# A change to a kernel

A Trainium2 kernel in Tile. Each change is traced through the code before it is run; then its result is given, and at the end why.

## The inputs

From the reference program:

~~~python
D_MODEL = 1024
BATCH = 1
SEQ = 512
DEPTH = 2
N_A = DEPTH // 2
N_B = DEPTH - N_A
N_VRES = max(N_A - 1, 0)
HEAD_DIM = 64
N_HEADS = D_MODEL // HEAD_DIM
D_FF = 4 * D_MODEL
DECAY_LORA = 64
AAA_LORA = 64
MV_LORA = 32
GATE_LORA = 160
Q_BLOCK = 128
N_MOD = 6
NORM_EPS = 1e-6
GN_EPS = 64e-5
L2_EPS = 1e-12
CTX_LEN = 256
GRID_W = 64
N_MIXERS = 2
EXPAND = 2
D_INNER = EXPAND * D_MODEL
MLSTM_HEADS = 4
MLSTM_HEAD_DIM = D_INNER // MLSTM_HEADS
CHUNK = 64
CONV_K = 3
FOURIER_GROUPS = 8
FOURIER_GROUP_DIM = D_INNER // FOURIER_GROUPS
N_MLSTM_LAYERS = (DEPTH + 1) // 2
N_FOURIER_LAYERS = DEPTH // 2
LAST_MLSTM = ((DEPTH - 1) // N_MIXERS) * N_MIXERS
EPS = 1e-6
H = MLSTM_HEADS
DH = MLSTM_HEAD_DIM
_drawn_inputs = setup_inputs
def setup_inputs(seed=0):
    out = dict(first_inputs(seed))
    for name, value in second_inputs(seed + 1).items():
        if name != "x":
            out[name + "_2"] = value
    return out
def setup_inputs(seed=0):
    import zlib
    import numpy as np
    out = dict(_drawn_inputs(seed))
    spreads = {}
    factors = {'rw_w1': 8.0,
     'rw_w2': 8.0,
     'rw_kk': 3.925,
     'rw_ka': 3.745,
     'rw_lnw': 4.175,
     'rw_lnb': 6.234,
     'kv_norm_g': 8.0,
     'kv_mod_b': 8.0,
     'kv_kg': 8.0,
     'fx_qg': 8.0,
     'm_conv_b_2': 2.97,
     'm_b_i_2': 8.0}
    for name, (base, spread) in spreads.items():
        noise = np.random.default_rng([zlib.crc32(name.encode()), seed]).standard_normal(out[name].shape)
        drawn = base * np.exp(spread * noise) if base else spread * noise
        out[name] = __import__('jax').numpy.asarray(drawn.astype(out[name].dtype))
    for name, factor in factors.items():
        out[name] = (out[name] * factor).astype(out[name].dtype)
    return out
~~~

## The kernel

This version passes the check below. Parts that the changes do not touch are left out, as marked.

~~~python
from itertools import chain
from contextlib import ExitStack, contextmanager, nullcontext
import numpy as np
import concourse.bass as bass
import concourse.tile as tile
from concourse import mybir
F32 = mybir.dt.float32
F32R = mybir.dt.float32r
BF16 = mybir.dt.bfloat16
F16 = mybir.dt.float16
U8 = mybir.dt.uint8
AF = mybir.ActivationFunctionType
# ... lines 13 to 18 left out
T = 512
# ... lines 20 to 29 left out
    ident = np.eye(128, dtype=np.float32)
# ... lines 31 to 34 left out
    c128 = np.concatenate([ident, bd, strict, incl, neg_up, neg_up.T], 1)
# ... lines 36 to 50 left out
class Net:
    def __init__(self, tc, st, A):
        self.tc, self.nc, self.A, self.st = tc, tc.nc, A, st
        self.cp = st.enter_context(tc.tile_pool(name="const", bufs=1))
        self.wp = st.enter_context(tc.tile_pool(name="wts", bufs=2))
        self.dr = st.enter_context(tc.tile_pool(name="dram", bufs=1, space=DRAM))
        self._n = 0
        self.pools, self.slots, self.banks, self.tabled = [], {}, {}, 0
# ... lines 59 to 63 left out
    def phase(self, name, slots, banks, side=None):
        tc = self.tc
        with ExitStack() as st:
            pool = st.enter_context(tc.tile_pool(name=name, bufs=1, side=side, reuse_waits="tile"))
            mine = [(self.slots, t, (pool, n)) for t, n in slots.items()]
            if banks:
                pp = st.enter_context(tc.tile_pool(name=name + "_ps", bufs=1, space=PSUM, side=side, reuse_waits="tile"))
                mine += [(self.banks, t, (pp, n)) for t, n in banks.items()]
            self.pools.append(pool)
            for where, t, e in mine:
                where.setdefault(t, []).append(e)
            yield
            self.pools.remove(pool)
            for where, t, e in mine:
                where[t].remove(e)
# ... lines 79 to 84 left out
        before = users(self.tabled)
# ... lines 86 to 94 left out
    def slot(self, shape=(128, 512), dt=F32, tag="a"):
        tag = self.alias.get(tag, tag)
        pool, n = self.slots[tag][-1]
        return pool.tile(list(shape), dt, tag=tag, name=tag, bufs=n)
    def fixed(self, shape, dt=F32, name="fix"):
        self._n += 1
        return self.pools[-1].tile(list(shape), dt, name=f"{name}{self._n}", bufs=1)
    def act(self, w, dt=F32):
        return self.slot((128, w), dt, tag="c" if w < 512 and self.slots.get("c") else "a")
    def bank(self, shape=(128, 512), dt=F32, tag="p"):
        pool, n = self.banks[tag][-1]
        return pool.tile(list(shape), dt, tag=tag, name=tag, bufs=n)
    def const(self, shape, dt=F32, name=None):
        self._n += 1
        return self.cp.tile(list(shape), dt, name=f"{name or 'k'}{self._n}")
    def token(self, n):
        return self.cp.tile([128, n], F32, tag="token", name="token", bufs=12)
    def small(self, shape, dt=F32, tag="s", bufs=4):
        pool, n = (self.slots.get(tag) or [(self.pools[-1], bufs)])[-1]
        return pool.tile(list(shape), dt, tag=tag, name=tag, bufs=n)
    def split(self, src, w=512):
        nc = self.nc
        h, l = self.act(w, F32R), self.act(w, F32R)
        nc.scalar.copy(h, src)
        nc.vector.tensor_tensor(l, src, h.bitcast(F32), op=ALU.subtract)
        return h, l
    def split_into(self, h, l, src):
        nc = self.nc
        nc.scalar.copy(h, src)
        nc.vector.tensor_tensor(l, src, h.bitcast(F32), op=ALU.subtract)
        return h, l
    def mm3(self, out, a, b, start, stop):
        mm = self.nc.tensor.matmul
        mm(out, a[0], b[0], start=start, stop=False)
        mm(out, a[0], b[1], start=False, stop=False)
        mm(out, a[1], b[0], start=False, stop=stop)
    def weights(self, src, nk, nn):
        nc = self.nc
        s = self.wp.tile([128, nk, nn], F32, tag="ws", name="ws", bufs=3)
        nc.sync.dma_start(s, src.rearrange("(k p) n -> p k n", p=128))
        h = self.wp.tile([128, nk, nn], F32R, tag="wh", name="wh")
        l = self.wp.tile([128, nk, nn], F32R, tag="wl", name="wl")
        i = nc.scalar.copy(h, s)
        k = nc.vector.tensor_tensor(l, s, h.bitcast(F32), op=ALU.subtract)
        if self.hold:
            self.after(i.ins, self.hold[0].ins.name)
            self.after(k.ins, self.hold[1].ins.name)
            self.hold = None
        return h, l
    def after(self, i, name):
        self.tc.add_manual_dep(i, name, mybir.DependencyInfo(mybir.DependencyClass.NoSync, mybir.DependencyReason.DATA), reason="order")
    def linear_halves(self, pairs, src, cols, evac, steps, whole=False, tags=("p",), w=None):
        nk, (c0, c1) = len(pairs), cols
        nj = (c1 - c0) // 128
        wh, wl = w or self.weights(src[:, c0:c1], nk, c1 - c0)
# ... lines 150 to 164 left out
    def linear(self, groups, src, cols, evac, nn=2048, late=False, then=lambda: None):
        nk = len(groups[0][0])
# ... lines 167 to 178 left out
        for c0 in range(n0, n1, nn):
# ... lines 180 to 183 left out
            for _, w in groups:
                half = None
                for j in range(nj):
                    if w <= 256 and nj <= 2:
                        half = self.bank((128, 2, 256)) if half is None else half
# ... lines 189 to 191 left out
            for k0 in range(0, nk, kstep):
                fetch()
                wh, wl = ahead.pop(0)
                cut = kstep - 2 if c0 == n0 and late else kstep
                for ks in (range(cut), range(cut, kstep)):
                    for j in range(nj):
                        m = min(128, cn - j * 128)
                        sl = slice(j * 128, j * 128 + m)
# ... lines 200 to 207 left out
    def flush(self):
        post, self.post = self.post, []
        for f in post:
            f()
    def linear_tok(self, pairs, src, cols, ntt, evac, between=iter(())):
        nk = len(pairs)
        for c0 in range(cols[0], cols[1], 256):
            wh, wl = self.weights(src[:, c0:c0 + 256], nk, 256)
            for tt in range(ntt):
                p = self.bank((128, 256))
                sl = slice(tt * 128, tt * 128 + 128)
                for k in range(nk):
                    xh, xl = pairs[k]
                    self.mm3(p, (xh[:, sl], xl[:, sl]), (wh[:, k], wl[:, k]), start=(k == 0), stop=(k == nk - 1))
                evac(tt, (c0 - cols[0]) // 256, p)
            next(between, None)
# ... lines 224 to 230 stand in the diff
        self.ones = self.one_row[:, 0:128]
        self.zero8 = self.const([128, 8], name="zero")
        nc.gpsimd.memset(self.zero8, 0.0)
        self.eps = {}
        for n, e in ((1e-6, 1e-6), (64e-5, 64e-5), ("ln", float(10.0 * np.log(2.0)))):
# ... lines 236 to 249 stand in the diff
        nc.vector.tensor_copy(self.lev, lv)
        self.neg16 = self.const([128, 2, 128], BF16, name="neg")
        nc.vector.tensor_copy(self.neg16, c[:, 4:6])
        self.id_bf = self.const([128, 128], BF16, name="idb")
        nc.vector.tensor_copy(self.id_bf, self.ident)
        self.id_h4 = self.const([128, 4, 128], F16, name="idh4")
        nc.vector.tensor_copy(self.id_h4, self.ident.unsqueeze(1).to_broadcast([128, 4, 128]))
        self.id_h = self.id_h4[:, 0]
        self.sel = self.const([32, 40], name="sel")
# ... lines 259 to 263 left out
        self.quads = self.const([128, 32], name="quads")
        nc.vector.tensor_tensor(self.quads, c[:, 0, 0:32], c[:, 0, 32:64], op=ALU.add)
        for k in (64, 96):
# ... lines 267 to 319 stand in the diff
    def PW(self, name, j, n):
        cols = self.pcol[name][j:j + n]
        out, i = [], 0
        while i < n:
            k = i
            while k + 1 < n and cols[k + 1][0] is cols[i][0]:
                k += 1
            out.append((i, k - i + 1, cols[i][0][:, cols[i][1]:cols[k][1] + 1]))
            i = k + 1
        return out
    def silu_cols(self):
        nc = self.nc
        self.ca = {}
# ... lines 333 to 337 left out
    def matvec(self, src, bias, outs):
        nc = self.nc
        acc = [self.slot((128, 1024), tag="ma") for _ in outs]
# ... lines 341 to 343 left out
        for k in range(0, 8, step):
            s = self.slot((128, 1, 1024), tag="mb") if own else self.stage([128, 2, 1024])
            nc.sync.dma_start(s, src[k * 128:(k + step) * 128].rearrange("(k p) n -> p k n", p=128))
            for i in range(step):
                for (cn, _), a in zip(outs, acc):
                    cc = self.ca[cn][:, k + i:k + i + 1]
# ... lines 350 to 358 left out
        for a in acc:
            t = self.slot((128, 1024), tag="mb") if own else self.stage([128, 1024])
            nc.vector.transpose(t, a)
            r = self.small([128, 8, 4], tag="mr", bufs=2)
# ... lines 363 to 365 left out
        for (cn, dst), r in zip(outs, rs):
            p = self.bank((128, 8), tag=self.bgbank)
            for q in range(4):
                nc.tensor.matmul(p[32 * q:32 * q + 32], self.quads, r[:, :, q], start=True, stop=True)
# ... lines 370 to 403 stand in the diff
            outs = []
            for cn, name in names:
                t = self.const([128, 8], name="v")
                outs.append((cn, t))
            yield from self.matvec(src[:, i * 1024:i * 1024 + 1024], (bias, bi * 8), outs)
            for (_, name), (_, t) in zip(names, outs):
                if add:
                    self.add1(t)
                self.vec[name] = t
            yield
# ... lines 414 to 432 left out
        for _ in range(self.bg_on):
# ... lines 434 to 436 left out
        while name not in self.vec:
# ... lines 438 to 453 left out
        nc.scalar.activation(y, x, AF.Ln, scale=ln_scale)
        nc.scalar.activation(y, y, AF.Exp, scale=-0.5, bias=bias)
# ... lines 456 to 490 left out
        nc.scalar.activation(y, p, AF.Ln, scale=1.0 / 1024, bias=self.eps[1e-6])
        nc.vector.tensor_scalar(x, p, 1.0 / 1024, 1e-6, op0=ALU.mult, op1=ALU.add)
        nc.scalar.activation(y, y, AF.Exp, scale=-0.5)
# ... lines 494 to 496 left out
    def second_half(self, apply, at=((0, 0, 4),)):
        R = self.ss[0][:, 2]
# ... lines 499 to 505 left out
    def rstd_of(self, p, n):
        nc = self.nc
        x, r, t = (self.token(p.shape[-1]) for _ in range(3))
        nc.scalar.activation(r, p, AF.Ln, scale=1.0 / n, bias=self.eps[1e-6])
        nc.vector.tensor_scalar(x, p, 1.0 / n, 1e-6, op0=ALU.mult, op1=ALU.add)
        nc.scalar.activation(r, r, AF.Exp, scale=-0.5)
        self.newton(r, x, t)
        return r
    def spread(self, r, w=512, tag="p"):
        return self.over_ones(self.diag(r, w), w, tag)
    def diag(self, r, w):
        ntt = w // 128
# ... lines 518 to 523 left out
        R = self.bank((128, w), tag=tag)
        self.nc.tensor.matmul(R, self.ones, dg, start=True, stop=True)
        return R
    def rstd(self, xs, w=512):
        nc = self.nc
        n = len(xs)
        ntt = w // 128
        acc = None
        for k, x in enumerate(xs):
            sq = self.act(w)
            nc.scalar.activation(sq, x, AF.Square)
            if acc is None:
                acc = sq
            else:
                a2 = self.act(w)
                (nc.vector if k >= n - 2 else nc.gpsimd).tensor_tensor(a2, acc, sq, op=ALU.add)
                acc = a2
        p = self.bank((128, ntt))
        for tt in range(ntt):
            nc.tensor.matmul(p[:, tt:tt + 1], acc[:, tt * 128:tt * 128 + 128], self.ones[:, 0:1], start=True, stop=True)
        return self.spread(self.rstd_of(p, 128 * n), w)
    def add_to(self, xs, j, p, gt, norm=True, hf=None):
# ... lines 546 to 551 left out
    def add_linear(self, xs, gt, pairs, src, tags=("p",)):
        nk = len(pairs)
# ... lines 554 to 557 left out
        self.linear_halves(pairs, src, (n, 1024), lambda j, hf, p: self.add_to(xs, n // 128 + j, p, gt, True, hf),
                           self.first_half((1, 0, 4) if nk == 8 else (1, 1, 0)), tags=tags, w=w[0])
    def modulated(self, pairs, xs, R, A, sh, ts=slice(0, 512)):
        nc = self.nc
        us = {}
        for j in range(len(xs) + 2):
            if j < len(xs):
                u = us[j] = self.act(ts.stop - ts.start)
                nc.vector.scalar_tensor_tensor(u, xs[j][:, ts], A[:, j:j + 1], R, op0=ALU.mult, op1=ALU.mult)
            j -= 2
            if j >= 0:
                h, l = (t[:, ts] for t in pairs[j])
# ... lines 570 to 592 stand in the diff
            o = self.wp.tile([128, 1024], F32, tag="ws", name="ws", bufs=3)
            for half in range(2):
                p = self.bank()
                for q in range(4):
                    nc.tensor.transpose(p[:, q * 128:q * 128 + 128], xs[half * 4 + q][:, tt * 128:tt * 128 + 128], self.ident)
                (nc.scalar.copy if half else nc.vector.tensor_copy)(o[:, half * 512:half * 512 + 512], p)
            nc.sync.dma_start(dst[tt * 128:(tt + 1) * 128], o)
    def mlp(self, xs, A, sh, gt, up, down, last, hook):
        nc = self.nc
        hs = [(self.slot(dt=F32R), self.slot(dt=F32R)) for _ in range(8)]
        steps = self.second_half(lambda R, ts: self.modulated(hs, xs, R, A, sh, ts))
        for q in range(4):
# ... lines 605 to 621 left out
            else:
                self.linear([(hid, 512)], src, (0, 1024), lambda j, pp: self.add_to(xs, j, pp[0], gt, q == 3 and last), late=True)
    def dram(self, shape, name):
        return self.dr.tile(list(shape), F32, name=name)
    def reload(self, ap, shape=(128, 512)):
        t = self.slot(shape)
        self.nc.sync.dma_start(t, ap)
        return t
    def save(self, ap, t):
# ... lines 631 to 722 stand in the diff
            cs = self.slot(tag="h")
            nc.vector.tensor_tensor_scan(cs, self.seg, sg, 0.0, op0=ALU.mult, op1=ALU.add)
            cs4 = cs.rearrange("p (c h t) -> p c h t", c=4, h=2)
            mid = self.small([128, 4], tag="mid", bufs=8)
            nc.gpsimd.tensor_copy(mid, cs4[:, :, 0, 63])
# ... lines 728 to 734 stand in the diff
        with self.table():
            for c0 in range(0, 8, 2):
                ks = {}
                cols = (c0 * 128, c0 * 128 + 256)
                def ev_k(j, pp):
                    a, cs, mid = rate[c0 + j], cum[c0 + j], mids[c0 + j]
                    j += c0
                    s1, k = self.slot(), self.slot()
                    nc.scalar.activation(s1, pp[0], AF.Square, scale=self.P("rw_kk", j))
                    nc.scalar.copy(k, pp[0])
                    ex = self.slot((128, 4, 129), tag="ex")
# ... lines 746 to 762 left out
                    nc.vector.scalar_tensor_tensor(s1, k, self.P("rw_kk", j), y, op0=ALU.mult, op1=ALU.mult)
# ... lines 764 to 787 left out
        nc, d, src = self.nc, self.rwd, self.A["rw_wo"][0]
# ... lines 789 to 798 left out
        def evac(c0, pp):
            for q in range(2):
                self.add_to(xs, c0 // 128 + q, pp[q], gt)
        early = []
        for c0 in (0, 256):
# ... lines 804 to 808 left out
        for _, w, pp in early:
            products(w, pp, [6])
        for _ in tail:
            pass
        ys[7] = self.split(self.y7)
        for c0, w, pp in early:
# ... lines 815 to 888 left out
        for n, src in zip(("bt", "kt"), t["src"]):
# ... lines 890 to 898 left out
        mm = nc.tensor.matmul
# ... lines 900 to 910 left out
        mm(p, self.bd, rk, start=True, stop=True)
# ... lines 912 to 929 left out
        mm(p, self.bd, ys, start=True, stop=True)
        y0 = self.slot(tag="f")
        nc.vector.scalar_tensor_tensor(y0, p, -1.0 / 64, ys, op0=ALU.mult, op1=ALU.add)
        sq = self.slot(tag="f")
# ... lines 934 to 936 left out
        mm(p, self.bd, sq, start=True, stop=True)
        rs = sq
        nc.scalar.activation(rs, p, AF.Ln, scale=1.0 / 64, bias=self.eps[64e-5])
        nc.scalar.activation(rs, rs, AF.Exp, scale=-0.5)
        yield
        nc.vector.scalar_tensor_tensor(y0, y0, self.P("rw_lnw", j), rs, op0=ALU.mult, op1=ALU.mult)
        nc.vector.scalar_tensor_tensor(y0, y0, self.P("rw_lnb", j), vf, op0=ALU.add, op1=ALU.add)
# ... lines 944 to 950 left out
        mm = nc.tensor.matmul
        ar = t["ar"][q]
        v, bt, kt, gsc, GT, Hs, QT, yl = (t[n] for n in ("v", "bt", "kt", "gsc", "GT", "Hs", "QT", "yl"))
        def bank(shape, dt=F32):
            return self.bank(shape, dt, tag="q")
        cs = slice(2 * q, 2 * q + 2)
        Bm, Km = self.slot((128, 2, 2, 2, 128), tag=f"B{st}"), self.slot((128, 2, 2, 2, 128), tag="K")
        for src, mat in zip(t["src"], (Bm, Km)):
# ... lines 959 to 968 left out
        rhs, low = self.slot((128, 2, 2, 128), tag=f"x{st}"), self.slot((128, 2, 2, 128), F32R, tag=f"x{st}")
# ... lines 970 to 1002 left out
        nc.vector.tensor_tensor(f(low), f(rhs), f(p1), op=ALU.add)
# ... lines 1004 to 1029 left out
        mm = nc.tensor.matmul
        Z = self.Z[st]
        if st in self.fresh:
# ... lines 1033 to 1104 left out
        nc, A, d = self.nc, self.A, self.fd
# ... lines 1106 to 1144 left out
        def ev_v(tt, c, p):
            t = self.slot((128, 256))
            (nc.scalar.copy if tt % 2 else nc.vector.tensor_copy)(t, p)
            self.save(d["fv"][tt, :, c * 256:c * 256 + 256], t)
# ... lines 1149 to 1153 left out
    def fox_attend(self, hm, out):
        nc, d = self.nc, self.fd
        mm = nc.tensor.matmul
# ... lines 1157 to 1171 left out
        def weights(j):
            s = self.stage([128, 8, 128])
            nc.sync.dma_start(s, self.A["fx_wqg"][0][:, 1024 + j * 128:1152 + j * 128].rearrange("(k p) n -> p k n", p=128))
            h, l = (self.wp.tile([128, 8, 128], F32R, tag=t, name=t) for t in ("wh", "wl"))
            nc.scalar.copy(h, s)
            nc.gpsimd.tensor_tensor(l, s, h.bitcast(F32), op=ALU.subtract)
            gates[j] = h, l, self.bank(tag="g")
# ... lines 1179 to 1189 left out
        def scores(h):
# ... lines 1191 to 1203 left out
            P = heads[h] = self.slot((128, 1280), tag="P")
# ... lines 1205 to 1228 left out
        def turn(h):
            P = heads[h]
# ... lines 1231 to 1239 left out
        def mix(h):
            j, e = h // 2, h % 2
            r = slice(64 * e, 64 * e + 64)
            vh, vl = pairs[j][3:]
            th, tl = heads.pop(h)
            op = self.bank(tag="o")
            for sb in range(4):
                c = slice(rev[sb], rev[sb + 1])
                for i, (a, b) in enumerate(((vh, th), (vh, tl), (vl, th))):
                    mm(op[0:64, sb * 128:], a[:, sb, r], b[:, c], start=(sb == 0 and i == 0), stop=(sb == 3 and i == 2))
            nc.vector.scalar_tensor_tensor(out[j][r], gates[j][r], 1.0, op[0:64], op0=ALU.add, op1=ALU.mult)
# ... lines 1251 to 1274 left out
        xs, acc = [], None
# ... lines 1276 to 1299 left out
        R = self.over_ones(dg, 256)
# ... lines 1301 to 1306 left out
        r1 = self.rstd_of(self.sums(), 1024)
        p = self.sums(which=1)
        x, r2, t, r12 = (self.token(4) for _ in range(4))
        nc.vector.tensor_tensor(x, r1, r1, op=ALU.mult)
        nc.vector.scalar_tensor_tensor(x, p, 1.0 / 1024, x, op0=ALU.mult, op1=ALU.mult)
        nc.scalar.activation(r2, x, AF.Ln, bias=self.eps[1e-6])
        nc.vector.tensor_scalar(x, x, 1e-6, None, op0=ALU.add)
        nc.scalar.activation(r2, r2, AF.Exp, scale=-0.5)
        self.newton(r2, x, t)
        nc.vector.tensor_tensor(r12, r1, r2, op=ALU.mult)
# ... lines 1317 to 1350 left out
        nc, A = self.nc, self.A
# ... lines 1352 to 1355 left out
        src = A["m_w_in_2"][0]
        w = [self.weights(src[:, c:c + 256], 8, 256) for c in (0, 256)]
        pc = [self.bank((128, 2, 256)) for _ in range(2)]
# ... lines 1359 to 1420 left out
                    nc.vector.scalar_tensor_tensor(xs[j], xs[j], self.P("final_g", j), R, op0=ALU.mult, op1=ALU.mult)
# ... lines 1422 to 1434 left out
        nc, A = self.nc, self.A
# ... lines 1436 to 1446 left out
        mm = self.nc.tensor.matmul
# ... lines 1448 to 1454 left out
        nc, A, d = self.nc, self.A, self.md
        mm = nc.tensor.matmul
        ks = 512.0 ** -0.5
# ... lines 1458 to 1515 left out
            nc.vector.scalar_tensor_tensor(u, u, self.P("m_ln_w_2", f), z, op0=ALU.mult, op1=ALU.mult)
            nc.vector.scalar_tensor_tensor(v, v, self.P("m_skip_2", f), z, op0=ALU.mult, op1=ALU.mult)
# ... lines 1518 to 1521 left out
        nc, A = self.nc, self.A
# ... lines 1523 to 1744 left out
    def fourier(self, xs, mA, msh, gt):
# ... lines 1746 to 1748 left out
        with self.phase("fo", {"z": 5}, {}):
# ... lines 1750 to 1790 left out
            with self.phase("fb", {"u": 4, "b": 2, "f": 2, "y": 12}, {"p": 8}):
                self.sstag = "z"
                for half in range(4):
                    ys = []
                    for g in (2 * half, 2 * half + 1):
# ... lines 1796 to 1802 left out
                        for k in range(2):
                            a, b = self.bank((128, 258)), self.bank((128, 256))
                            for o, c0, n0, n1 in ((a, 0, 0, 258), (b, 256, 256, 512)):
                                ks = slice(c0 + k * 128, c0 + k * 128 + 128)
# ... lines 1807 to 1823 left out
    def residual(self):
        cm = self.tc.tile_pool(name="res", bufs=1, reuse_waits="tile")
# ... lines 1826 to 1831 left out
    def layer_mlp(self, xs, l, upto, last=True, hook=lambda: None):
        with self.phase("mlp", {"a": 51 if l == 0 else 46}, {"p": 8}):
            with self.table():
                self.mlp(xs, self.gain(f"norm_mlp_g{l}", self.need(f"sc2{l}")), self.need(f"sh2{l}"), self.need(f"gt2{l}"),
                         self.A["mlp_up"][l], self.A["mlp_down"][l], last, hook)
                if last == "twice":
                    r = self.stats_twice()
            self.settle(upto)
        return r if last == "twice" else None
    def run(self):
        nc, A = self.nc, self.A
        self.bg, self.vec = self.vectors(), {}
# ... lines 1844 to 1872 stand in the diff
                tail = self.rwkv_core()
            xs, cm = self.residual()
            for j in range(8):
                self.save(xs[j], xd[j])
            with self.phase("f2", {"a": 24}, {"p": 7}):
# ... lines 1878 to 1880 left out
        with self.phase("bg", {"ma": 2, "mb": 2, "mr": 2}, {}, "right"):
            self.bg_on, self.bg_upto, self.bg_wait = 3, "gt21", 3
            self.layer_mlp(xs, 0, "gt21")
        kg, mg = self.gain("kv_norm_g", self.need("kvsc")), self.gain("norm_mix_g1", self.need("sc11"))
# ... lines 1885 to 1888 left out
        def hook():
            self.settle("ag1")
            bg.__exit__(None, None, None)
            mx.__enter__()
            self.gate_weights()
            self.side = self.context(A["ctx_2"][0], self.gain("norm_g_20", v["ascc"]), v["ashc"], hc)
        bg.__enter__()
        self.bg_on, self.bg_upto, self.bg_wait = 3, "ag1", 3
        r1, r12 = self.layer_mlp(xs, 1, "ag1", "twice", hook)
# ... lines 1898 to 1905 left out
        G = self.gain("norm_g_20", v["asc0"])
# ... lines 1907 to 1935 left out
~~~

## The check

Each version is built for the chip and then run in the instruction-level simulator with its race detector on. The run must end, and the outputs must be finite and agree with the reference within bounds. A version can fail by a data race, a semaphore race, a deadlock, NaN or inf, wrong values, a read of memory that it has not written, or a refusal by the build. The simulator fills memory that was never written with NaN and refuses most reads of bytes that still belong to an earlier tile. Tile gives a tile its slot at its first write; tiles of one tag take their slots in the order in which the code first writes them, while other ready work may be reordered; a deadlock over slots is found when the kernel is built.

## Change 1, to the kernel above

~~~diff
--- before.py
+++ after.py
@@ -224,7 +224,8 @@
     def setup(self):
         nc, A = self.nc, self.A
         c = self.c128 = self.const([128, 6, 128], name="c128")
-        nc.sync.dma_start(c, A["k_c128"].rearrange("p (a b) -> p a b", b=128))
+        flat = c.rearrange("p a b -> p (a b)")
+        nc.sync.dma_start(flat[:, 0:128], A["k_c128"][:, 0:128])
         self.ident, self.bd, self.tri = c[:, 0], c[:, 1], c[:, 2:4]
         self.one_row = self.const([128, 768], name="ones")
         nc.gpsimd.memset(self.one_row, 1.0)
@@ -236,14 +237,14 @@
             t = self.eps[n] = self.const([128, 1], name="eps")
             nc.gpsimd.memset(t, e)
         self.pcol = {}
-        self.params(("c", "c_2", "c_ctx_2", "norm_mix_g0", "mod_b0"))
-    def late_setup(self):
+    def late_constants(self):
         nc, A, c = self.nc, self.A, self.c128
-        mus = tuple(f"mu{i}" for i in range(6))
-        self.params(mus + ("rw_a0", "rw_w0", "rw_kk", "rw_ka", "rw_rk", "rw_lnw", "rw_lnb"))
+        nc.sync.dma_start(c.rearrange("p a b -> p (a b)")[:, 128:], A["k_c128"][:, 128:])
         self.seg = self.fixed([128, 512])
         nc.gpsimd.memset(self.seg, 1.0)
         nc.gpsimd.memset(self.seg.rearrange("p (a b) -> p a b", b=64)[:, :, 0:1], 0.0)
+    def late_setup(self):
+        nc, A, c = self.nc, self.A, self.c128
         lv = self.stage((128, 8, 128))
         nc.sync.dma_start(lv.rearrange("p a b -> p (a b)"), A["k_levels"])
         self.lev = self.const([128, 8, 128], U8, name="lev")
@@ -267,53 +268,48 @@
             nc.vector.tensor_tensor(self.quads, self.quads, c[:, 0, k:k + 32], op=ALU.add)
         self.nid = self.const([8, 8], name="nid")
         nc.vector.tensor_scalar(self.nid, c[:8, 0, 0:8], -1.0, None, op0=ALU.mult)
-        rest = ["norm_mix_g1", "mod_b1", "b_ada_20", "b_ada_21", "kv_mod_b", "norm_mlp_g0", "norm_mlp_g1", "norm_g_20", "norm_g_21",
-                "kv_norm_g", "final_g", "norm_f_2", "kv_kg", "fx_qg", "m_conv_b_2", "m_ln_w_2", "m_skip_2"]
-        self.params(rest + [f"conv{y}{x}" for y in range(3) for x in range(3)])
-    def param_rows(self, n):
-        A = self.A
-        if n.startswith("mu"):
-            ap = A["rw_mu"][0, int(n[2:])]
-        elif n.startswith("conv"):
-            ap = A["m_conv_w_2"][0, int(n[4]), int(n[5]), 0]
-        elif n == "rw_rk":
-            ap = A[n][0].rearrange("h n -> (h n)")
-        elif n in A:
-            ap = A[n][0] if len(A[n].shape) == 2 else A[n]
-        else:
-            ap = A[n[:-1]][int(n[-1])]
-        return ap.rearrange("(a b) -> a b", b=128)
-    def params(self, names):
+    def param_groups(self):
+        def all_of(n, rows, parts):
+            return [(n, 0, rows, parts)]
+        def two(n, k):
+            return all_of(n, 2 * k, [(f"{n}0", k), (f"{n}1", k)])
+        def one(n, k):
+            return all_of(n, k, [(n, k)])
+        conv = [(f"conv{y}{x}", 16) for y in range(3) for x in range(3)]
+        return [
+            one("c", 8) + one("c_2", 8) + one("c_ctx_2", 8) + two("norm_mix_g", 8) + [("mod_b", 0, 48, [("mod_b0", 48)])]
+            + [p for n in ("rw_a0", "rw_w0", "rw_kk", "rw_ka", "rw_rk") for p in one(n, 8)],
+            all_of("rw_mu", 48, [(f"mu{i}", 8) for i in range(6)]) + one("rw_lnw", 8) + one("rw_lnb", 8) + two("b_ada_2", 24) + one("kv_mod_b", 16),
+            [("mod_b", 48, 48, [("mod_b1", 48)])] + two("norm_mlp_g", 8) + two("norm_g_2", 8)
+            + [p for n in ("kv_norm_g", "final_g", "norm_f_2", "kv_kg", "fx_qg") for p in one(n, 8 if n[-2:] != "kg" and n[-2:] != "qg" else 1)],
+            [("m_conv_w_2", 0, 128, conv[:8])],
+            [("m_conv_w_2", 128, 16, conv[8:])] + [p for n in ("m_conv_b_2", "m_ln_w_2", "m_skip_2") for p in one(n, 16)],
+        ]
+    def load_params(self, group, tag="a"):
         nc, A = self.nc, self.A
-        cur, used, dst = None, 0, None
-        def flush():
-            p = self.bank((128, used))
-            nc.tensor.transpose(p, cur[:used], self.ident[:used, :used])
-            nc.vector.tensor_copy(dst[:, :used], p)
-        for name in names:
-            ap = None if name in ("kv_kg", "fx_qg") else self.param_rows(name)
-            n = 1 if ap is None else ap.shape[0]
-            done = 0
-            cols = []
-            while done < n:
-                if cur is None:
-                    cur, used, dst = self.slot((128, 128)), 0, self.const([128, 128], name="pc")
-                m = min(n - done, 128 - used)
-                if ap is None:
-                    for e in range(2):
-                        src = A[name][0] if name == "fx_qg" else A[name]
-                        nc.sync.dma_start(cur[used:used + 1, e * 64:e * 64 + 64], src.rearrange("(a b) -> a b", a=1))
-                else:
-                    nc.sync.dma_start(cur[used:used + m], ap[done:done + m])
-                cols += [(dst, used + q) for q in range(m)]
-                done += m
-                used += m
-                if used == 128:
-                    flush()
-                    cur = None
-            self.pcol[name] = cols
-        if cur is not None:
-            flush()
+        t, r = self.slot((128, 128), tag=tag), 0
+        for n, r0, rows, _ in group:
+            ap = A[n]
+            if n in ("kv_kg", "fx_qg"):
+                ap = ap.rearrange("(a b) -> a b", a=1) if n == "kv_kg" else ap
+                for e in range(2):
+                    nc.sync.dma_start(t[r:r + 1, e * 64:e * 64 + 64], ap)
+            else:
+                names = "abcdef"[:len(ap.shape)]
+                flat = ap if len(names) == 1 else ap.rearrange(" ".join(names) + " -> (" + " ".join(names) + ")")
+                nc.sync.dma_start(t[r:r + rows], flat.rearrange("(r q) -> r q", q=128)[r0:r0 + rows])
+            r += rows
+        return t, r, group
+    def turn_params(self, t, used, group):
+        nc = self.nc
+        p, dst = self.bank((128, used)), self.const([128, 128], name="pc")
+        nc.tensor.transpose(p, t[:used], self.ident[:used, :used])
+        nc.vector.tensor_copy(dst[:, :used], p)
+        r = 0
+        for _, _, _, parts in group:
+            for name, rows in parts:
+                self.pcol[name] = [(dst, r + q) for q in range(rows)]
+                r += rows
     def P(self, name, j=0):
         t, q = self.pcol[name][j]
         return t[:, q:q + 1]
@@ -370,34 +366,48 @@
             for o, m, ap in self.PW(bias[0], bias[1], 8):
                 nc.vector.tensor_tensor(dst[:, o:o + m], p[:, o:o + m], ap, op=ALU.add)
         self.midway = False
-    def first_vectors(self):
+    def first_loads(self, hook):
         nc, A = self.nc, self.A
-        acc = self.slot(), self.slot()
+        w = {}
+        tags = ["m"] * 16 + ["n"] * 8 + ["h"] * 8
+        for k in range(8):
+            for col in (1, 0):
+                for half in range(2):
+                    t = w[k, col, half] = self.slot(tag=tags[len(w)])
+                    c0 = col * 1024 + half * 512
+                    nc.sync.dma_start(t, A["mod_w"][0, k * 128:(k + 1) * 128, c0:c0 + 512])
+            hook(k)
+        return w
+    def first_vectors(self, w, on_pe, spread):
+        nc = self.nc
+        acc = {(col, half): self.slot() for col in (1, 0) for half in range(2)}
         sh, sc = self.const([128, 8], name="v"), self.const([128, 8], name="v")
-        p = self.bank((128, 8))
-        nc.tensor.matmul(p, self.ident, self.zero8, start=True, stop=False)
-        for k in range(0, 8, 2):
-            for col in (0, 1):
-                s = self.stage([128, 2, 1024])
-                nc.sync.dma_start(s, A["mod_w"][0, k * 128:(k + 2) * 128, col * 1024:(col + 1) * 1024].rearrange("(k p) n -> p k n", p=128))
-                for i in range(2):
-                    cc = self.ca["c"][:, k + i:k + i + 1]
-                    if col == 0:
-                        for j in range(8):
-                            nc.tensor.matmul(p[:, j:j + 1], s[:, i, j * 128:j * 128 + 128], cc, start=False, stop=(k + i == 7 and j == 7))
-                        continue
-                    for a, w in zip(acc, (s[:, i, 0:512], s[:, i, 512:1024])):
-                        if k + i == 0:
-                            nc.vector.tensor_scalar(a, w, cc, None, op0=ALU.mult)
-                        else:
-                            nc.vector.scalar_tensor_tensor(a, w, cc, a, op0=ALU.mult, op1=ALU.add)
-        q = self.bank((128, 8))
-        for j in range(8):
-            nc.tensor.matmul(q[:, j:j + 1], acc[j // 4][:, j % 4 * 128:j % 4 * 128 + 128], self.ones[:, 0:1], start=True, stop=True)
-        for ps, dst, b in ((p, sh, 0), (q, sc, 8)):
-            for o, m, ap in self.PW("mod_b0", b, 8):
+        p, q = self.bank((128, 8)), self.bank((128, 8))
+        for ps in (p, q):
+            nc.tensor.matmul(ps, self.ident, self.zero8, start=True, stop=False)
+        begun = set()
+        for k in range(8):
+            cc = self.ca["c"][:, k:k + 1]
+            for col in (1, 0):
+                if col == 0 and k in on_pe:
+                    for j in range(8):
+                        nc.tensor.matmul(p[:, j:j + 1], w[k, 0, j // 4][:, j % 4 * 128:j % 4 * 128 + 128], cc, start=False, stop=False)
+                    continue
+                for half in range(2):
+                    a = acc[col, half]
+                    if (col, half) in begun:
+                        nc.vector.scalar_tensor_tensor(a, w[k, col, half], cc, a, op0=ALU.mult, op1=ALU.add)
+                    else:
+                        nc.vector.tensor_scalar(a, w[k, col, half], cc, None, op0=ALU.mult)
+                        begun.add((col, half))
+            if k == 1:
+                R = spread()
+        for col, ps, dst in ((1, q, sc), (0, p, sh)):
+            for j in range(8):
+                nc.tensor.matmul(ps[:, j:j + 1], acc[col, j // 4][:, j % 4 * 128:j % 4 * 128 + 128], self.ones[:, 0:1], start=False, stop=(j == 7))
+            for o, m, ap in self.PW("mod_b0", col * 8, 8):
                 nc.vector.tensor_tensor(dst[:, o:o + m], ps[:, o:o + m], ap, op=ALU.add)
-        return sc, sh
+        return sc, sh, R
     def vectors(self):
         A = self.A
         def one(src, i, bias, bi, names, add=False):
@@ -570,23 +580,33 @@
                 i = nc.scalar.activation(h, us[j], AF.Identity, bias=sh[:, j:j + 1])
                 k = nc.vector.scalar_tensor_tensor(l, us[j], sh[:, j:j + 1], h.bitcast(F32), op0=ALU.add, op1=ALU.subtract)
         self.latest = i, k
-    def load_tok(self, src, n, tag=None):
-        nc = self.nc
-        ntt = n // 128
+    def load_tok(self, src):
         st = []
-        for a in range(0, ntt, 2):
-            s = self.wp.tile([128, 2, 1024], F32, tag="ws", name="ws", bufs=3)
-            nc.sync.dma_start(s, src[a * 128:(a + 2) * 128].rearrange("(t p) f -> p t f", p=128))
-            st.append(s)
-        xs = []
+        for a in range(0, 4, 2):
+            s = self.stage([128, 2, 1024])
+            for t in range(2):
+                self.nc.sync.dma_start(s[:, t], src[(a + t) * 128:(a + t + 1) * 128])
+            st += [s[:, 0], s[:, 1]]
+        return st
+    def turn_tok(self, st, tag):
+        nc = self.nc
+        xs, sq = [], []
         for j in range(8):
-            p = self.bank((128, n))
-            for tt in range(ntt):
-                nc.tensor.transpose(p[:, tt * 128:tt * 128 + 128], st[tt // 2][:, tt % 2, j * 128:j * 128 + 128], self.ident)
-            x = self.act(n) if tag is None else self.slot((128, n), tag=tag)
+            p = self.bank()
+            for tt in range(4):
+                nc.tensor.transpose(p[:, tt * 128:tt * 128 + 128], st[tt][:, j * 128:j * 128 + 128], self.ident)
+            x = self.slot(tag=tag)
             (nc.vector.tensor_copy if j % 2 else nc.scalar.copy)(x, p)
             xs.append(x)
-        return xs
+            t = self.slot()
+            nc.scalar.activation(t, x, AF.Square)
+            sq.append(t)
+        p = self.bank((128, 4))
+        nc.tensor.matmul(p, self.ident, self.zero8[:, :4], start=True, stop=False)
+        for j in range(8):
+            for tt in range(4):
+                nc.tensor.matmul(p[:, tt:tt + 1], sq[j][:, tt * 128:tt * 128 + 128], self.ones[:, 0:1], start=False, stop=(j == 7))
+        return xs, p
     def store_tok(self, xs, dst, tts):
         nc = self.nc
         for tt in tts:
@@ -631,92 +651,99 @@
         self.nc.sync.dma_start(ap, t)
     def stage(self, shape, dt=F32):
         return self.wp.tile(list(shape), dt, tag="ws", name="ws", bufs=3)
-    def pad_weights(self, pieces, nk, n):
-        nc = self.nc
-        h, l = self.wp.tile([128, nk, n], F32R, tag="wh", name="wh"), self.wp.tile([128, nk, n], F32R, tag="wl", name="wl")
+    def packed(self, pieces, nk, n, rest=None):
+        nc = self.nc
+        h = self.wp.tile([128, nk, n], F32R, tag="wh", name="wh")
         s = self.stage([128, nk, n])
-        nc.gpsimd.memset(s, 0.0)
-        for r0, r1, k0, k1, c0, c1, ap in pieces:
-            nc.sync.dma_start(s[r0:r1, k0:k1, c0:c1], ap)
-        nc.scalar.copy(h, s)
-        nc.vector.tensor_tensor(l, s, h.bitcast(F32), op=ALU.subtract)
+        top = 0
+        for r0, r1, c0, c1, ap in pieces:
+            nc.sync.dma_start(s[r0:r1, :, c0:c1], ap)
+            top = max(top, r1)
+        nc.scalar.copy(h[:top], s[:top])
+        if rest:
+            nc.vector.tensor_tensor(h[rest], s[rest], h[rest].bitcast(F32), op=ALU.subtract)
+            return h
+        l = self.wp.tile([128, nk, n], F32R, tag="wl", name="wl")
+        nc.vector.tensor_tensor(l[:top], s[:top], h[:top].bitcast(F32), op=ALU.subtract)
         return h, l
-    def small_linear(self, pieces, act, evac):
-        wts = [self.pad_weights(p, 1, 1024) for p in pieces]
-        for j in range(8):
-            p = self.bank()
-            for i, (wh, wl) in enumerate(wts):
-                sl = slice(j * 128, j * 128 + 128)
-                self.mm3(p, (wh[:, 0, sl], wl[:, 0, sl]), act[i], start=(i == 0), stop=(i == len(wts) - 1))
-            evac(j, p)
-    def rwkv_front(self, hs, xx):
+    def value_weights(self, c):
+        return self.weights(self.A["rw_wv"][0][:, c * 256:c * 256 + 256], 8, 256)
+    def rwkv_front(self, hs, xx, begin, w0):
         nc, A = self.nc, self.A
         mm = nc.tensor.matmul
         S = (8, 128, 512)
         d = self.rwd = {n: self.dram(S, n) for n in ("ta", "tb", "tk", "tr", "rk", "gg", "yy")}
         d["gs"] = self.dram((8, 128, 4), "gs")
         d["vv"] = self.dram((4, 128, 1024), "vv")
-        def mix1(m, j):
+        def mix1(m, j, tag):
             u = self.slot()
             if j % 2 or m == 3:
                 nc.vector.scalar_tensor_tensor(u, xx[j], self.P(f"mu{m}", j), hs[j], op0=ALU.mult, op1=ALU.add)
             else:
                 nc.scalar.activation(u, xx[j], AF.Copy, scale=self.P(f"mu{m}", j))
                 nc.gpsimd.tensor_tensor(u, u, hs[j], op=ALU.add)
-            return self.split_into(self.slot(dt=F32R, tag="m"), self.slot(dt=F32R, tag="m"), u)
-        def mix(m):
-            return [mix1(m, j) for j in range(8)]
+            h, l = self.slot(dt=F32R, tag=tag), self.slot(dt=F32R, tag=tag)
+            nc.scalar.copy(h, u)
+            return h, l, u
+        def mix(m, tag):
+            out = []
+            for j in range(9):
+                if j:
+                    h, l, u = out[j - 1]
+                    nc.vector.tensor_tensor(l, u, h.bitcast(F32), op=ALU.subtract)
+                if j < 8:
+                    if m == 3:
+                        begin(j)
+                    out.append(mix1(m, j, tag))
+            return [t[:2] for t in out]
         def kp(ap):
             return ap.rearrange("(k p) n -> p k n", p=128)
         def c4(t):
             return t.rearrange("p (c t) -> p c t", c=4)
-        def ev_v(tt, c, p):
-            t = self.slot((128, 256))
-            (nc.scalar.copy if tt % 2 else nc.vector.tensor_copy)(t, p)
-            self.save(d["vv"][tt, :, c * 256:c * 256 + 256], t)
-        out = {}
-        def lora():
-            wh, wl = self.pad_weights([(0, 128, 0, 8, 0, 64, kp(A["rw_w1"][0])), (0, 128, 0, 8, 192, 256, kp(A["rw_a1"][0]))], 8, 256)
-            pl = self.bank()
-            for m in range(2):
-                sl = slice(m * 128, m * 128 + 128)
-                for k in range(8):
-                    self.mm3(pl, (wh[:, k, sl], wl[:, k, sl]), mix1(1 if m == 0 else 4, k), start=(m == 0 and k == 0), stop=(m == 1 and k == 7))
-                if m == 0:
-                    yield
-            la = self.slot()
-            nc.scalar.activation(la[0:64], pl[0:64], AF.Tanh)
-            nc.scalar.copy(la[64:128], pl[64:128])
-            out["la"] = self.split(la)
-            yield
-            wh, wl = self.pad_weights([(0, 128, 0, 8, 0, 160, kp(A["rw_g1"][0]))], 8, 256)
-            ps = [self.bank(), self.bank()]
+        wv = self.value_weights
+        def value(c, w, ps, ks, tts):
+            for k in ks:
+                for tt in tts:
+                    sl = slice(tt * 128, tt * 128 + 128)
+                    self.mm3(ps[tt], (mv[k][0][:, sl], mv[k][1][:, sl]), (w[0][:, k], w[1][:, k]), start=(k == 0), stop=(k == 7))
+            if ks[-1] < 7:
+                return
+            for tt in tts:
+                t = self.slot((128, 256))
+                (nc.scalar.copy if tt % 2 else nc.vector.tensor_copy)(t, ps[tt])
+                self.save(d["vv"][tt, :, c * 256:c * 256 + 256], t)
+        def low(w, xs, cols=slice(0, 128)):
+            p = self.bank()
             for k in range(8):
-                x = mix1(5, k)
-                for j in range(2):
-                    sl = slice(j * 128, j * 128 + 128)
-                    self.mm3(ps[j], (wh[:, k, sl], wl[:, k, sl]), x, start=(k == 0), stop=(k == 7))
-            out["ga"] = []
-            for p in ps:
-                g = self.slot()
-                nc.scalar.activation(g, p, AF.Sigmoid)
-                out["ga"].append(self.split(g))
-            yield
-        self.linear_tok(mix(3), A["rw_wv"][0], (0, 1024), 4, ev_v, lora())
-        la, ga = out["la"], out["ga"]
-        mk, mr = mix(2), mix(0)
+                self.mm3(p[:cols.stop - cols.start], (w[0][:, k, cols], w[1][:, k, cols]), xs[k], start=(k == 0), stop=(k == 7))
+            return p
+        def stacked(t):
+            h = self.slot(dt=F32R)
+            nc.scalar.copy(h, t)
+            r = self.slot(dt=F32R)
+            nc.scalar.copy(r[0:64], h[0:64])
+            nc.vector.tensor_tensor(r[64:128], t[64:128], h[64:128].bitcast(F32), op=ALU.subtract)
+            return r
+        def twice(n):
+            return [(0, 128, c, c + 64, kp(A[n][0])) for c in (0, 64)]
+        def second(n):
+            return self.packed([(r, r + 64, 0, 1024, A[n][0].unsqueeze(1)) for r in (0, 64)], 1, 1024)
+        def low2(w, x, evac):
+            for j in range(8):
+                p = self.bank()
+                sl = slice(j * 128, j * 128 + 128)
+                mm(p, w[0][:, 0, sl], x, start=True, stop=False)
+                mm(p, w[1][0:64, 0, sl], x[0:64], start=False, stop=True)
+                evac(j, p)
         def ev_g(j, p):
             g = self.slot()
-            nc.vector.tensor_copy(g, p)
+            (nc.vector.tensor_copy if j % 2 else nc.scalar.copy)(g, p)
             self.save(d["gg"][j], g)
-        self.small_linear([[(0, 128, 0, 1, 0, 1024, A["rw_g2"][0][0:128].unsqueeze(1))],
-                           [(0, 32, 0, 1, 0, 1024, A["rw_g2"][0][128:160].unsqueeze(1))]], ga, ev_g)
         rate, cum, mids = [], [], []
         def ev_a(j, p):
             a = self.slot(tag="h")
             nc.scalar.activation(a, p, AF.Sigmoid, bias=self.P("rw_a0", j))
             rate.append(a)
-        self.small_linear([[(64, 128, 0, 1, 0, 1024, A["rw_a2"][0].unsqueeze(1))]], [la], ev_a)
         def ev_w(j, p):
             sg = self.slot()
             nc.scalar.activation(sg, p, AF.Sigmoid, bias=self.P("rw_w0", j))
@@ -728,7 +755,48 @@
             nc.vector.tensor_tensor(cs4[:, :, 0], cs4[:, :, 0], mid.unsqueeze(2).to_broadcast([128, 4, 64]), op=ALU.subtract)
             cum.append(cs)
             mids.append(mid)
-        self.small_linear([[(0, 64, 0, 1, 0, 1024, A["rw_w2"][0].unsqueeze(1))]], [la], ev_w)
+        ps = [self.bank((128, 256)) for _ in range(4)]
+        mv = mix(3, "m")
+        value(0, w0, ps, range(8), range(4))
+        w1, wa = wv(1), self.packed(twice("rw_w1"), 8, 128)
+        x = mix(1, "n")
+        value(1, w1, [self.bank((128, 256)) for _ in range(4)], range(8), range(4))
+        w2 = wv(2)
+        p = low(wa, x)
+        la = self.slot()
+        nc.scalar.activation(la, p, AF.Tanh)
+        la = stacked(la)
+        wa = self.packed(twice("rw_a1"), 8, 128)
+        x = mix(4, "n")
+        value(2, w2, [self.bank((128, 256)) for _ in range(4)], range(8), range(4))
+        w3 = wv(3)
+        aa = stacked(low(wa, x))
+        wg = self.packed([(0, 128, 0, 160, kp(A["rw_g1"][0]))] + [(0, 128, c, c + 32, kp(A["rw_g1"][0][:, 128:160])) for c in (160, 192)], 8, 256)
+        x = mix(5, "n")
+        value(3, w3, [self.bank((128, 256)) for _ in range(4)], range(8), range(4))
+        ps = low(wg, x), low(wg, x, slice(128, 224))
+        mk = mix(2, "m")
+        for g in self.param_groups()[2:]:
+            self.turn_params(*self.load_params(g))
+        g0, g1 = self.slot(), self.slot()
+        nc.scalar.activation(g0, ps[0], AF.Sigmoid)
+        nc.scalar.activation(g1[:96], ps[1][:96], AF.Sigmoid)
+        g0 = self.split(g0)
+        gh = self.slot(dt=F32R)
+        nc.scalar.copy(gh[:96], g1[:96])
+        nc.vector.tensor_tensor(gh[32:64], g1[32:64], gh[32:64].bitcast(F32), op=ALU.subtract)
+        low2(second("rw_a2"), aa, ev_a)
+        wa = self.packed([(0, 128, 0, 1024, A["rw_g2"][0][0:128].unsqueeze(1))], 1, 1024)
+        wb = self.packed([(r, r + 32, 0, 1024, A["rw_g2"][0][128:160].unsqueeze(1)) for r in (0, 32, 64)], 1, 1024, slice(64, 96))
+        for j in range(8):
+            p = self.bank()
+            sl = slice(j * 128, j * 128 + 128)
+            self.mm3(p, (wa[0][:, 0, sl], wa[1][:, 0, sl]), g0, start=True, stop=False)
+            mm(p, wb[0:96, 0, sl], gh[0:96], start=False, stop=True)
+            ev_g(j, p)
+        mr = mix(0, "n")
+        low2(second("rw_w2"), la, ev_w)
+        self.late_setup()
         one_ka = self.small([128, 8], tag="ka", bufs=1)
         for o, n, ap in self.PW("rw_ka", 0, 8):
             nc.vector.tensor_scalar(one_ka[:, o:o + n], ap, -1.0, 1.0, op0=ALU.mult, op1=ALU.add)
@@ -1844,29 +1912,38 @@
         xd = self.dram((8, 128, 512), "xd")
         pre = self.phase("pre", {"src0": 2, "ar0": 2, "v0": 1, "gsc": 4}, {}, "right")
         pre.__enter__()
-        with self.phase("f0", {"a": 12, "m": 32, "h": 16, "ex": 2}, {"p": 8}):
+        with self.phase("f0", {"a": 12, "m": 16, "n": 16, "h": 16, "ex": 2}, {"p": 8}):
             self.setup()
+            groups = self.param_groups()
+            g = self.load_params(groups[0])
+            st = self.load_tok(A["x"][0])
+            self.turn_params(*g)
             self.silu_cols()
-            xs = self.load_tok(A["x"][0], 512, "m")
+            late = []
+            def hook(k):
+                if k == 1:
+                    late.append(self.load_params(groups[1]))
+            w = self.first_loads(hook)
+            w0 = self.value_weights(0)
+            self.late_constants()
+            xs, p = self.turn_tok(st, "n")
+            self.turn_params(*late[0])
+            hs, xx = [], []
             with self.table():
-                R = self.rstd(xs)
-            sc, sh = self.first_vectors()
-            for j in range(8):
-                self.save(xd[j], xs[j])
-            self.late_setup()
+                sc, sh, R = self.first_vectors(w, range(4), lambda: self.spread(self.rstd_of(p, 1024)))
             G = self.gain("norm_mix_g0", sc)
-            hs, xx = [], []
-            for j in range(8):
-                u = self.slot(tag="h")
-                nc.vector.scalar_tensor_tensor(u, xs[j], G[:, j:j + 1], R, op0=ALU.mult, op1=ALU.mult)
-                nc.scalar.activation(u, u, AF.Identity, bias=sh[:, j:j + 1])
-                hs.append(u)
-            for u in hs:
-                e = self.slot(tag="h")
-                nc.gpsimd.tensor_tensor(e[:, 1:], u[:, :511], u[:, 1:], op=ALU.subtract)
-                nc.scalar.activation(e[:, 0:1], u[:, 0:1], AF.Copy, scale=-1.0)
-                xx.append(e)
-            self.rwkv_front(hs, xx)
+            def begin(j):
+                while len(hs) < min(8, j + 3):
+                    j = len(hs)
+                    u, e = self.slot(tag="h"), self.slot(tag="h")
+                    nc.vector.scalar_tensor_tensor(u, xs[j], G[:, j:j + 1], R, op0=ALU.mult, op1=ALU.mult)
+                    nc.scalar.activation(u, u, AF.Identity, bias=sh[:, j:j + 1])
+                    nc.gpsimd.tensor_tensor(e[:, 1:], u[:, :511], u[:, 1:], op=ALU.subtract)
+                    nc.scalar.activation(e[:, 0:1], u[:, 0:1], AF.Copy, scale=-1.0)
+                    hs.append(u)
+                    xx.append(e)
+                    self.save(xd[j], xs[j])
+            self.rwkv_front(hs, xx, begin, w0)
         with self.phase("cend", {"GT": 2, "Hs": 2, "QT": 2, "yl": 2, "f": 4, "m": 3}, {"pf": 1}, "right"):
             with self.phase("bg", {"ma": 1, "mr": 2}, {}, "right"):
                 self.bg_on, self.bg_upto = 1, "gt20"
~~~

### Trace

1. Inventory, in diff order.
 - `setup`: DMAs only columns 0:128 of `c128`. `late_constants` DMAs the rest and builds `seg`.
 - `param_groups`, `load_params`, `turn_params`: replace `params`. One "a" slot, one "p" bank and one [128,128] constant per group.
 - `first_loads`, `first_vectors`: 32 tiles on tags m(16), n(8), h(8), four "a" accumulators, banks p and q.
 - `load_tok`, `turn_tok`: two "ws" stages, eight "n" tiles, eight "a" squares.
 - `packed` replaces `pad_weights`: no memset, optional `rest`.
 - `rwkv_front`: new order of mixes, value banks, low-rank products; tags m, n, h, a.
 - `run`: phase f0 becomes a 12, m 16, n 16, h 16, ex 2, with p 8.

2. Parameter rows. Group 0: 8+8+8+16+48+5·8 = 128. Group 1: 48+8+8+48+16 = 128. Group 2: 48+16+16+24+2 = 106. Group 3 is 128 and group 4 is 16+48 = 64. None exceeds the 128 partitions of `t`. `conv[:8]` at 16 rows each covers rows 0:128 of the weight, and `conv[8:]` takes 128:144. The order of `parts` matches the loaded order.

3. Who writes `c128` before its reads? `self.ident` is `c[:, 0]`, covered by the first DMA. `bd`, `tri` and `neg16` need columns from 128 on. `late_setup` reads `c[:, 4:6]`, and it now runs well after `late_constants`. These reads are covered.

4. `first_loads` counts: the tag list is 16 m, 8 n, 8 h, total 32 = 8·2·2. `turn_tok` adds eight "n" tiles, 16 in all, so it waits on none. `begin` then asks for 16 "h" tiles. Eight fit beside the weights and the other eight wait for `first_vectors` to finish with the h-tagged weights, which depends on none of those new tiles. `mix(3, "m")` likewise waits only on consumed weights.

5. PSUM accumulation in `first_vectors`. Each of p and q gets a full-width `start=True` product with `zero8`, then `start=False` columns. The bits are set over all eight columns, so each later product accumulates. For `k` in 0..3 column 0 goes through the PE directly. The rest goes through `acc[0, half]`, begun at k=4 by `tensor_scalar`. Each accumulator is written before it is updated.

6. Partition starts. `stacked` uses 0 and 64. `gh[32:64]` pairs with `g1[32:64]`, the same quadrant. `h[64:96]` pairs with `s[64:96]`. The gate product over 96 rows is hi·hi, lo·hi, hi·lo. The algebra matches `mm3`, and `low2` supplies its lo-weight product through `w[1][0:64]` with `x[0:64]`.

7. Does every `packed` call fill the tile it reads? `twice` writes columns 0:64 and 64:128 of 128. `second` writes rows 0:64 and 64:128 at full width. `wb` covers rows 0:96 and `top` is 96. For `wg`, n is 256, and the pieces cover 0:160, 160:192 and 192:224. Columns 224:256 of all eight k blocks receive nothing, because the old `nc.gpsimd.memset(s, 0.0)` is gone. Yet `nc.scalar.copy(h[:top], s[:top])` reads all 256 columns. The "ws" slot has been used by earlier 8 KiB tiles. That is a read of stale bytes when simulated, although the matmuls use only columns up to 224.

8. Slots in the latter half of `rwkv_front`. After `mix(3)`, hs holds 8 "h" tiles and xx holds 8: all 16 slots. Their last readers are the eight `mix1(0, j, "n")` calls of `mr = mix(0, "n")`, which read `xx[j]` and `hs[j]`. Before that line in the code stands `low2(second("rw_a2"), aa, ev_a)`, and `ev_a` does `a = self.slot(tag="h")`, first written by the Sigmoid activation. In the old code `mk, mr = mix(2), mix(0)` preceded `ev_a`.

9. Can the scheduler save this by running `mix(0)` ahead? Its first write for j=0 is `nc.scalar.activation(u, ...)` into `u = self.slot()`, tag "a". Tiles of tag "a" are first written in code order, and ahead of that `u` are the eight `g = self.slot()` of `ev_g`. Each `g` is copied from a bank made in the gate loop.

10. Are those gate banks obtainable? `p` has 8 banks. `low2` for `rw_a2` takes eight, j=0..7, each released only when `ev_a(j)` has read it. `ev_a(0)` cannot write its "h" tile, so it does not run. The same holds for j=1..7, which follow in the tag's order. The gate loop's first `self.bank()` is the ninth tile and waits for bank j=0.

11. The chain closes. `ev_a(0)` waits for an "h" slot. That slot waits for `mix1(0, ·)`, whose `u` waits for `g` in `ev_g(0)`. `g` waits for the gate bank, and the gate bank waits for `ev_a(0)`. The twelve "a" slots do not help, since order within the tag blocks rather than count. The alias table lies in omitted lines; the printed phase declares "h" with 16 slots, and no printed line renames it.

12. Remaining places. "a" tiles held across the gate part are la, aa, the g0 pair and gh: five of 12. The value banks, 4 at a time, plus one or two for `low`, fit 8. `cum` needs eight more "h" tiles after `rate`. Those would fit only after all hs and xx are gone, which its placement after `mix(0)` allows.

13. Weighing. Two faults were found. The slot cycle of steps 8 to 11 comes from exact counts (16 of 16 "h", 8 of 8 "p") and does not depend on timing. It is met while the kernel is scheduled at build. The unwritten columns 224:256 of the `wg` stage would be met only in the simulator. The expected first failure is a deadlock over slots.

Verdict before the run: it deadlocks (chance of passing: 3 in 100).

### Result

The version deadlocked.

~~~text
DeadlockException: Deadlock detected!
Tile gs_2121 (needed by I-2122, InstMemset from kernel.py::821) is waiting for a slot of tag 'gs' (without tag= or offset=, a tile's tag is its name) of pool 'f0' (bufs=4); all of that tag's slots are held by gs_1719, gs_1734, gs_1913, gs_1928.
Tile v0_3360 (needed by I-3361, InstDMACopy from kernel.py::651) is waiting for a slot of tag 'v0' (without tag= or offset=, a tile's tag is its name) of pool 'pre' (bufs=1); all of that tag's slots are held by v0_2050.
Tile h_1374 (needed by I-1375, InstActivation from kernel.py::745) is waiting for a slot of tag 'h' (without tag= or offset=, a tile's tag is its name) of pool 'f0' (bufs=16); all of that tag's slots are held by h_415, h_416, h_422, h_423, h_429, h_430, h_436, h_437, h_443, h_444, h_450, h_451, h_457, h_458, h_464, h_465.
Tile p_1424 (needed by I-1425, InstMatmult from kernel.py::128) is waiting for a slot of tag 'p' (without tag= or offset=, a tile's tag is its name) of pool 'f0_ps' (bufs=8); all of that tag's slots are held by p_1371, p_1376, p_1381, p_1386, p_1391, p_1396, p_1401, p_1406.
Tile wh_1540 (needed by I-1544, InstTensorCopy from kernel.py::662) is waiting for a slot of tag 'wh' (without tag= or offset=, a tile's tag is its name) of pool 'wts' (bufs=2); all of that tag's slots are held by wh_1411, wh_1417.
Tile ws_1846 (needed by I-1847, InstDMACopy from kernel.py::134) is waiting for a slot of tag 'ws' (without tag= or offset=, a tile's tag is its name) of pool 'wts' (bufs=3); all of that tag's slots are held by ws_1541, ws_1652, ws_1738.
If the tiles on a line above must be live at the same time, raise bufs= for their tag or give some of them another tag.
  line 2007, in kernel: with tile.TileContext(nc) as tc, ExitStack() as st:
~~~

## Why change 1 failed

Another version passed the same check. Against the failing version (the hunks that bear on the fault; 3 others are left out):

~~~diff
--- before.py
+++ after.py
@@ -771,18 +771,18 @@
         value(2, w2, [self.bank((128, 256)) for _ in range(4)], range(8), range(4))
         w3 = wv(3)
         aa = stacked(low(wa, x))
-        wg = self.packed([(0, 128, 0, 160, kp(A["rw_g1"][0]))] + [(0, 128, c, c + 32, kp(A["rw_g1"][0][:, 128:160])) for c in (160, 192)], 8, 256)
+        wg = self.packed([(0, 128, 0, 160, kp(A["rw_g1"][0]))] + [(0, 128, c, c + 32, kp(A["rw_g1"][0][:, 128:160])) for c in (160, 192)], 8, 224)
         x = mix(5, "n")
         value(3, w3, [self.bank((128, 256)) for _ in range(4)], range(8), range(4))
         ps = low(wg, x), low(wg, x, slice(128, 224))
-        mk = mix(2, "m")
+        mk, mr = mix(2, "m"), mix(0, "n")
         for g in self.param_groups()[2:]:
             self.turn_params(*self.load_params(g))
         g0, g1 = self.slot(), self.slot()
         nc.scalar.activation(g0, ps[0], AF.Sigmoid)
         nc.scalar.activation(g1[:96], ps[1][:96], AF.Sigmoid)
-        g0 = self.split(g0)
-        gh = self.slot(dt=F32R)
+        g0 = self.split_into(self.slot(dt=F32R, tag="l"), self.slot(dt=F32R, tag="l"), g0)
+        gh = self.slot(dt=F32R, tag="l")
         nc.scalar.copy(gh[:96], g1[:96])
         nc.vector.tensor_tensor(gh[32:64], g1[32:64], gh[32:64].bitcast(F32), op=ALU.subtract)
         low2(second("rw_a2"), aa, ev_a)
@@ -794,7 +794,6 @@
             self.mm3(p, (wa[0][:, 0, sl], wa[1][:, 0, sl]), g0, start=True, stop=False)
             mm(p, wb[0:96, 0, sl], gh[0:96], start=False, stop=True)
             ev_g(j, p)
-        mr = mix(0, "n")
         low2(second("rw_w2"), la, ev_w)
         self.late_setup()
         one_ka = self.small([128, 8], tag="ka", bufs=1)
~~~

The message lists six waits; two of them, on "h" and "p", lie on the cycle. Tag "h" of `f0` has 16 slots, all held by the eight `u` and eight `e` made in `begin`. Their last readers are the `mix1` calls of `mr = mix(0, "n")`, which change 1 placed after the gate loop.

`low2(second("rw_a2"), aa, ev_a)` fills the eight "p" banks, `p_1371` to `p_1406`. Each needs `ev_a` to read it, and the first writes `h_1374`, one "h" tile more than the 16 that are held. The gate loop's first bank, `p_1424`, waits for one of those eight. `mix(0)` cannot run ahead, because its first `u = self.slot()` has tag "a" and follows the eight `g = self.slot()` of `ev_g`, which need gate banks. The waits on `wh`, `ws`, `gs` and `v0` are likely consequences, as they belong to later work.

The deciding rule is the stated check: tiles of one tag are first written in code order. The message confirms the holders.

`mk, mr = mix(2, "m"), mix(0, "n")` and the deletion of the later `mr` cure it: every reader of the 16 tiles then precedes `ev_a`. The old code had the same order through `mk, mr = mix(2), mix(0)`. The new tag "l" takes the split gate tiles off tag "a"; whether the move passes without it and the left-out hunks is not run.

On a chip. The build stops while the instructions are being ordered, so no program exists and nothing reaches a chip.

The trace in hindsight. Steps 8 to 11 decided it: 16 of 16 "h" and 8 of 8 "p" match the message's holders, and `h_1374` and `p_1424` are the waits derived. The "a" order link is not named in the message; it comes from the code and the stated order rule. Step 11 rested on the alias table in left-out lines; the message names tag 'h' of pool 'f0', which settles that doubt. The second fault of step 7, columns 224:256 of the `wg` stage read unwritten, is absent from the passing version, which packs with 224 instead of 256; 160+32+32 = 224. Its effect in the failing version is not run, since the build stopped first.

To carry over. When a change moves the last readers of a full tag below code that takes new tiles of that tag, check whether they can still run first. Their own tiles of another tag may be held behind that code by first-write order.
